# A change to a kernel

A Trainium2 kernel in Tile for eight cores. Each change is traced through the code before it is run; then its result is given, and at the end why.

## The reference

~~~python
import jax, jax.numpy as jnp
from jax import lax
import numpy as np
D_MODEL = 1024
BATCH = 1
SEQ = 1024
DEPTH = 1
CHUNK = 64
Q_BLOCK = 128
POOL_WIDTH = D_MODEL // 2
POOL_WINDOWS = (2, 4, 8, 16)
N_POOL_GROUPS = len(POOL_WINDOWS)
POOL_GROUP = POOL_WIDTH // N_POOL_GROUPS
SB_HEAD_DIM = 64
SB_HEADS = (D_MODEL // 2) // SB_HEAD_DIM
SB_WIDTH = SB_HEADS * SB_HEAD_DIM
IN_WIDTH = POOL_WIDTH + 3 * SB_WIDTH
N_BRANCHES = 2
D_FF = 4 * D_MODEL
RMS_EPS = 1e-6
kernel_name = "hybrid_pool_stickbreak_block"
def rmsnorm(x, gain):
    xf = x.astype(jnp.float32)
    y = xf * lax.rsqrt(jnp.mean(xf * xf, axis=-1, keepdims=True) + RMS_EPS)
    return (y * gain.astype(jnp.float32)).astype(x.dtype)
def multiscale_pool(u, w_pool_mix, pool_scale):
    S = u.shape[1]
    uf = u.astype(jnp.float32)
    cs = jnp.concatenate([jnp.zeros_like(uf[:, :1]), jnp.cumsum(uf, axis=1)], axis=1)
    hi = jnp.arange(S) + 1
    outs = []
    for g, w in enumerate(POOL_WINDOWS):
        c0, c1 = g * POOL_GROUP, (g + 1) * POOL_GROUP
        lo = jnp.maximum(hi - w, 0)
        csg = cs[:, :, c0:c1]
        win_sum = csg[:, hi] - csg[:, lo]
        count = (hi - lo).astype(jnp.float32)[None, :, None]
        pooled = win_sum / count - uf[:, :, c0:c1]
        outs.append(jnp.einsum('bsc,cd->bsd', pooled.astype(u.dtype), w_pool_mix[g]))
    y = jnp.concatenate(outs, axis=-1)
    return y * pool_scale
def stick_breaking_attention(q, k, v):
    S = q.shape[2]
    scale = SB_HEAD_DIM ** -0.5
    outs = []
    for blk in range(S // Q_BLOCK):
        t0, t1 = blk * Q_BLOCK, (blk + 1) * Q_BLOCK
        qb, kb, vb = q[:, :, t0:t1], k[:, :, :t1], v[:, :, :t1]
        z = jnp.einsum('bhqd,bhkd->bhqk', qb, kb).astype(jnp.float32) * scale
        mask = jnp.arange(t1)[None, :] < jnp.arange(t0, t1)[:, None]
        log_1mb = jnp.where(mask, jax.nn.log_sigmoid(-z), 0.0)
        tail = lax.cumsum(log_1mb, axis=3, reverse=True) - log_1mb
        attn = jnp.where(mask, jnp.exp(jax.nn.log_sigmoid(z) + tail), 0.0)
        outs.append(jnp.einsum('bhqk,bhkd->bhqd', attn.astype(vb.dtype), vb))
    return jnp.concatenate(outs, axis=2)
def setup_float32(seed: int = 0) -> dict:
    key = jax.random.key(0)
    ks = jax.random.split(key, 20)
    f32 = jnp.float32
    nrm = lambda k, shape, fan_in: jax.random.normal(k, shape, f32) * (fan_in ** -0.5)
    gain = lambda k, n: 1.0 + 0.02 * jax.random.normal(k, (n,), f32)
    return {
        "x": jax.random.normal(ks[0], (BATCH, SEQ, D_MODEL), f32),
        "g_pre_mix": gain(ks[1], D_MODEL),
        "w_in": nrm(ks[2], (D_MODEL, IN_WIDTH), D_MODEL),
        "w_pool_mix": nrm(ks[3], (N_POOL_GROUPS, POOL_GROUP, POOL_GROUP), POOL_GROUP),
        "pool_scale": gain(ks[4], POOL_WIDTH),
        "w_br_pool": nrm(ks[5], (POOL_WIDTH, D_MODEL), POOL_WIDTH),
        "w_br_sb": nrm(ks[6], (SB_WIDTH, D_MODEL), SB_WIDTH),
        "w_gate": nrm(ks[7], (D_MODEL, N_BRANCHES * D_MODEL), D_MODEL),
        "b_gate": 0.01 * jax.random.normal(ks[8], (N_BRANCHES * D_MODEL,), f32),
        "w_out": nrm(ks[9], (D_MODEL, D_MODEL), D_MODEL),
        "g_post_mix": gain(ks[10], D_MODEL),
        "g_pre_mlp": gain(ks[11], D_MODEL),
        "w_up": nrm(ks[12], (D_MODEL, D_FF), D_MODEL),
        "w_down": nrm(ks[13], (D_FF, D_MODEL), D_FF),
        "g_post_mlp": gain(ks[14], D_MODEL),
    }
def reference_float32(x, g_pre_mix, w_in, w_pool_mix, pool_scale, w_br_pool, w_br_sb,
              w_gate, b_gate, w_out, g_post_mix, g_pre_mlp, w_up, w_down, g_post_mlp):
    B, S, _ = x.shape
    for _layer in range(DEPTH):
        h = rmsnorm(x, g_pre_mix)
        proj = jnp.einsum('bsd,de->bse', h, w_in)
        u_pool = proj[..., :POOL_WIDTH]
        qkv = proj[..., POOL_WIDTH:].reshape(B, S, 3, SB_HEADS, SB_HEAD_DIM)
        q, k, v = (jnp.transpose(qkv[:, :, i], (0, 2, 1, 3)) for i in range(3))
        y_pool = jnp.einsum('bsc,cd->bsd', multiscale_pool(u_pool, w_pool_mix, pool_scale), w_br_pool)
        o_sb = stick_breaking_attention(q, k, v)
        o_sb = jnp.transpose(o_sb, (0, 2, 1, 3)).reshape(B, S, SB_WIDTH)
        y_sb = jnp.einsum('bsc,cd->bsd', o_sb, w_br_sb)
        gates = jax.nn.sigmoid(jnp.einsum('bsd,de->bse', h, w_gate) + b_gate)
        merged = gates[..., :D_MODEL] * y_pool + gates[..., D_MODEL:] * y_sb
        mix = jnp.einsum('bsd,de->bse', merged, w_out)
        x = x + rmsnorm(mix, g_post_mix)
        h2 = rmsnorm(x, g_pre_mlp)
        a = jnp.square(jax.nn.relu(jnp.einsum('bsd,df->bsf', h2, w_up)))
        ff = jnp.einsum('bsf,fd->bsd', a, w_down)
        x = x + rmsnorm(ff, g_post_mlp)
    return x
_drawn_inputs = setup_float32
def setup_float32(seed=0):
    import zlib
    import numpy as np
    out = dict(_drawn_inputs(seed))
    spreads = {}
    factors = {'g_pre_mix': 3.071,
     'pool_scale': 13.29,
     'b_gate': 23.428,
     'g_post_mix': 10.557,
     'g_pre_mlp': 37.414,
     'g_post_mlp': 60.537}
    for name, (base, spread) in spreads.items():
        noise = np.random.default_rng([zlib.crc32(name.encode()), seed]).standard_normal(out[name].shape)
        drawn = base * np.exp(spread * noise) if base else spread * noise
        out[name] = __import__('jax').numpy.asarray(drawn.astype(out[name].dtype))
    for name, factor in factors.items():
        out[name] = (out[name] * factor).astype(out[name].dtype)
    return out
def setup_inputs():
    return {k: jnp.asarray(v).astype(jnp.bfloat16) for k, v in setup_float32(0).items()}
def reference(**inputs):
    out = reference_float32(**{k: v.astype(jnp.float32) for k, v in inputs.items()})
    return jax.tree.map(lambda v: v.astype(jnp.bfloat16), out)
~~~

## The kernel

This version passes the check below.

~~~python
import functools
import ml_dtypes
import numpy as np
from concourse import bass, mybir
from concourse.libnrt import (
    TRN2_NUM_CORES_PER_NODE,
    PhysicalAddress,
    get_dma_mask_from_physical,
    logical_to_physical_core_id,
)
from concourse.kernels.custom_comms.operand import DstId, remote_transfer
BF = mybir.dt.bfloat16
FH = mybir.dt.float16
F32 = mybir.dt.float32
FR = mybir.dt.float32r
ACT = mybir.ActivationFunctionType
ALU = mybir.AluOpType
GROUPS = [list(range(8))]
NODE = TRN2_NUM_CORES_PER_NODE
EPS = 1e-6
WINDOWS = (2, 4, 8, 16)
def input_shard_spec():
    return {
        "w_up": (None, "hbm"),
        "w_down": ("hbm", None),
    }
@functools.cache
def _phys(node_id_4):
    return [logical_to_physical_core_id(lg, node_id_4, trn_type="TRN2") for lg in range(NODE)]
def _peers(arm):
    lg = arm.logical
    base = lg - lg % 8
    return _phys(arm.node_id_4)[base:base + 8], lg % 8
def _pick(mask, n, taken):
    es = [e for e in range(16) if (mask & ~taken) >> e & 1][:n]
    assert len(es) == n
    return sum(1 << e for e in es)
@functools.cache
def _spread(me, peers):
    masks = {p: get_dma_mask_from_physical(me, p) for p in peers}
    cross = 0xFFFF
    for m in masks.values():
        cross &= m
    out, taken = {}, 0
    for p in sorted(peers, key=lambda p: bin(masks[p]).count("1")):
        m = masks[p]
        if bin(m).count("1") == 16:
            m = m & ~cross
        out[p] = _pick(m, 2, taken)
        taken |= out[p]
    return out
@functools.cache
def _pair_plan(node_id_4):
    phys_of = [logical_to_physical_core_id(lg, node_id_4, trn_type="TRN2") for lg in range(NODE)]
    out = {}
    for lg, ps in enumerate(phys_of):
        pd = phys_of[lg ^ 1]
        out[ps] = (pd, get_dma_mask_from_physical(ps, pd))
    return out
def _bands():
    t = np.arange(128)
    d = t[None, :] - t[:, None]
    tab = np.zeros((8, 128, 3, 128), np.float32)
    for c in range(8):
        w = WINDOWS[c // 2]
        eye = (d == 0).astype(np.float32)
        near = ((d >= 0) & (d < w)).astype(np.float32)
        tab[c, :, 0] = near / w - eye
        tab[c, :, 1] = ((d + 128 < w) & (d + 128 >= 0)) / w
        tab[c, :, 2] = near / np.minimum(t + 1, w)[None, :] - eye
    return tab.astype(np.float16)
def kernel(tc, ins, outs):
    nc = tc.nc
    x2 = ins["x"][0]
    out = outs[0][0]
    eye = np.eye(128)
    ki, qi = np.arange(128)[:, None], np.arange(128)[None, :]
    c_id16 = nc.inline_tensor(eye.astype(np.float16), name="c_id16")
    cb = np.stack([eye, np.where(ki < qi, 0.0, -1e30)], 1).astype(ml_dtypes.bfloat16)
    c_b = nc.inline_tensor(np.ascontiguousarray(cb), name="c_b")
    tri = np.stack([-(ki >= qi).astype(np.float32), -np.ones((128, 128), np.float32), eye.astype(np.float32)], 1)
    c_tri = nc.inline_tensor(np.ascontiguousarray(tri), name="c_tri")
    c_band = nc.inline_tensor(_bands(), name="c_band")
    sp = nc.sync.partition_id()
    vp = nc.vector.partition_id()
    POOL = [mybir.EngineType.Pool]
    with (
        tc.sbuf_pool(name="const", bufs=1) as cp,
        tc.sbuf_pool(name="wts", bufs=1) as wp,
        tc.sbuf_pool(name="work", bufs=1) as wk,
        tc.sbuf_pool(name="rg", bufs=1) as rg,
        tc.tile_pool(name="psA", bufs=4, space=bass.MemoryType.PSUM) as psA,
        tc.tile_pool(name="psG", bufs=2, space=bass.MemoryType.PSUM) as psG,
        tc.tile_pool(name="psT", bufs=2, space=bass.MemoryType.PSUM) as psT,
    ):
        class Region:
            def __init__(self, base, size):
                self.base, self.size, self.at, self.tags = base, size, base, {}
            def tile(self, shape, dt, name, tag=None, bufs=1):
                n = int(np.prod(shape[1:])) * (2 if dt in (BF, FH) else 4)
                n = (n + 31) // 32 * 32
                if tag in self.tags:
                    off = self.tags[tag]
                else:
                    off = self.at
                    self.at += n * bufs
                    assert self.at <= self.base + self.size, (name, self.at - self.base, self.size)
                    if tag:
                        self.tags[tag] = off
                kw = dict(tag=tag) if tag else {}
                return rg.tile(list(shape), dt, name=name, offset=off, bufs=bufs, **kw)
            def again(self):
                return Region(self.base, self.size)
        KB = 1024
        early = Region(0, 48 * KB)
        attn = Region(48 * KB, 40 * KB - 256)
        gate = Region(88 * KB - 256, 32 * KB)
        def ps(dt=F32, shape=(128, 512)):
            return psA.tile(list(shape), dt, name="ps", tag="ps")
        def pg_(dt=F32, shape=(128, 512)):
            return psG.tile(list(shape), dt, name="pg", tag="pg")
        def psacc(dt=F32, shape=(128, 512)):
            return psT.tile(list(shape), dt, name="acc", tag="acc")
        cbt = cp.tile([128, 2, 128], BF, name="cbt")
        idb, mask = cbt[:, 0, :], cbt[:, 1, :]
        gpre = cp.tile([128, 8], BF, name="gpre")
        nc.scalar.dma_start(out=gpre[:], in_=ins["g_pre_mix"][:].rearrange("(k p) -> p k", p=128))
        id16 = cp.tile([128, 128], FH, name="id16")
        nc.scalar.dma_start(out=id16[:], in_=c_id16[:, :])
        nc.scalar.dma_start(out=cbt[:], in_=c_b[:, :, :])
        xb = []
        for j in range(4):
            t = early.tile([128, 1024], BF, name=f"xb{j}")
            nc.sync.dma_start(out=t[:], in_=x2[bass.ds((sp % 2) * 128 + 256 * j, 128), :])
            xb.append(t)
        wraw = early.tile([128, 8, 256], BF, name="wraw")
        for i in range(4):
            off = sp * 64 + (0 if i == 3 else 512 * (i + 1))
            nc.sync.dma_start(
                out=wraw[:, :, i * 64:(i + 1) * 64],
                in_=ins["w_in"][:, bass.ds(off, 64)].rearrange("(k p) c -> p k c", p=128),
            )
        xo = wk.tile([128, 1024], BF, name="xo")
        nc.sync.dma_start(out=xo[:], in_=x2[bass.ds(sp * 128, 128), :])
        trit = cp.tile([128, 3, 128], FR, name="trit")
        nc.sync.dma_start(out=trit[:].bitcast(F32), in_=c_tri[:, :, :])
        band = cp.tile([128, 3, 128], FH, name="band")
        nc.sync.dma_start(out=band[:], in_=c_band[bass.ds(sp, 1)].rearrange("o p a b -> p (o a) b"))
        bg = cp.tile([128, 16], BF, name="bg")
        psc = cp.tile([128, 4], BF, name="psc")
        gpl = cp.tile([128, 8], BF, name="gpl")
        qT = wk.tile([128, 1024], FH, name="qT")
        kT = wk.tile([128, 1024], FH, name="kT")
        order = mybir.DependencyInfo(mybir.DependencyClass.NoSync, mybir.DependencyReason.DATA)
        idle = cp.tile([128, 128], FH, name="idle")
        nc.gpsimd.memset(idle[:], 0.0)
        warm = psacc()
        def keep_warm(n, after=None):
            for _ in range(n):
                w_ = nc.tensor.matmul(warm[:, 0:128], lhsT=idle[:], rhs=idle[:], start=True, stop=True)
                if after is not None:
                    tc.add_manual_dep(w_.ins, after.ins.name, order, reason="between transposes")
        keep_warm(42)
        epsc = cp.tile([128, 2], F32, name="epsc")
        nc.gpsimd.memset(epsc[:, 0:1], EPS)
        nc.gpsimd.memset(epsc[:, 1:2], float(np.log(0.5)))
        def exchange(dst, body, total, sem=0):
            with tc.collective(replica_groups=GROUPS, shared_outs=[dst], sems=2) as cc:
                passed = cc.remote_sem_update_broadcast(cc.sems[1]).ins
                for arm in tc.SwitchCoreId(POOL, n=2 * NODE):
                    body(cc, arm)
                if total is not None:
                    cc.wait_inc(cc.sems[0], total, acquire=[dst])
                return cc.wait_inc(cc.sems[1], passed.remote_sem_inc(), acquire=[dst])
        def all_to_all(dst, src):
            def body(cc, arm):
                peers, me = _peers(arm)
                eng = _spread(int(arm) % NODE, tuple(peers))
                lo = 64 * (me % 2)
                cc.remote_dma_fused([
                    remote_transfer(dst_ids=[DstId(rid=arm.pa.rid, pnc=PhysicalAddress.from_phys(p).pnc)],
                                    dma_engine_mask=eng[p], remote_sem=cc.sems[0].sem,
                                    src=src[:, s, :], dst=dst[lo:lo + 64, me // 2, :])
                    for s, p in enumerate(peers)
                ])
            return exchange(dst[:], body, 16)
        def pair_send(dst, src):
            def body(cc, arm):
                pd, msk = _pair_plan(arm.node_id_4)[int(arm) % NODE]
                assert msk == 0xFFFF
                cc.remote_dma_fused([
                    remote_transfer(dst_ids=[DstId(rid=arm.pa.rid, pnc=PhysicalAddress.from_phys(pd).pnc)],
                                    dma_engine_mask=msk, remote_sem=cc.sems[0].sem, src=src, dst=dst)
                ])
            return exchange(dst, body, 16)
        gpre32 = cp.tile([128, 8], F32, name="gpre32")
        nc.gpsimd.tensor_copy(out=gpre32[:], in_=gpre[:])
        bg32 = cp.tile([128, 16], F32, name="bg32")
        psc32 = cp.tile([128, 4], F32, name="psc32")
        gpl32 = cp.tile([128, 8], F32, name="gpl32")
        nc.scalar.preload_act_table_set("natural_log_exp_and_others")
        nc.gpsimd.memset(qT[64:128, :], 0.0)
        nc.gpsimd.memset(kT[64:128, :], 0.0)
        wi = early.tile([128, 8, 256], FH, name="wi")
        hT = [early.tile([128, 2, 8, 128], FH, name=f"hT{j}") for j in range(4)]
        ssx = cp.tile([128, 5], F32, name="ssx")
        lnx = cp.tile([128, 5], F32, name="lnx")
        rsx = cp.tile([128, 5], F32, name="rsx")
        vu = wk.tile([128, 8, 128], FH, name="vu")
        op = wk.tile([128, 8, 128], FH, name="op")
        last = {}
        def chain(inst, eng):
            if eng in last:
                tc.add_manual_dep(inst.ins, last[eng].ins.name, order, reason="issue order")
            last[eng] = inst
            return inst
        def rstd(j, src):
            junk = early.tile([128, 1024], BF, name="junk", tag="junk", bufs=2)
            c = slice(j, j + 1)
            chain(nc.scalar.activation(out=junk[:], in_=src[:], func=ACT.Square, accum_out=ssx[:, c]), "a")
            chain(nc.scalar.activation(out=lnx[:, c], in_=ssx[:, c], func=ACT.Ln, scale=1.0 / 1024, bias=epsc[:, 0:1]), "a")
            return chain(nc.scalar.activation(out=rsx[:, c], in_=lnx[:, c], func=ACT.Exp, scale=-0.5), "a")
        def turn(j, src):
            xn = early.tile([128, 1024], FH, name=f"xn{j}")
            chain(nc.vector.tensor_scalar(out=xn[:], in0=src[:], scalar1=rsx[:, j:j + 1], scalar2=None, op0=ALU.mult), "v")
            pt = pg_(FH, (128, 8, 128))
            for k in range(8):
                t_ = nc.tensor.transpose(pt[:, k, :], xn[:, k * 128:(k + 1) * 128], id16[:])
            if j < 2:
                keep_warm(22, t_)
            return pt
        def evac(j, pt):
            chain(nc.vector.tensor_copy(out=hT[j][:, bass.ds(vp % 2, 1), :, :].rearrange("p o k c -> p (o k) c"), in_=pt[:]), "v")
        def wscale(lo, ks, eng):
            for k in ks:
                src, dst = wraw[:, k, lo:lo + 128], wi[:, k, lo:lo + 128]
                if eng == "a":
                    chain(nc.scalar.activation(out=dst, in_=src, func=ACT.Copy, scale=gpre32[:, k:k + 1]), "a")
                else:
                    chain(nc.vector.tensor_scalar(out=dst, in0=src, scalar1=gpre32[:, k:k + 1], scalar2=None, op0=ALU.mult), "v")
        def hold(dmas, gate_):
            for d in dmas:
                tc.add_manual_dep(d.ins, gate_.ins.name, mybir.DependencyInfo(mybir.DependencyClass.Sync, mybir.DependencyReason.DATA), reason="after the exchange")
        arrived = cp.tile([1, 4], FH, name="arrived")
        def project(g):
            cs, r2 = slice(g * 256, (g + 1) * 256), slice(2 * g, 2 * g + 2)
            pq = ps(F32, (128, 2, 128))
            for k in range(8):
                nc.tensor.matmul(pq[:], lhsT=wi[:, k, 0:128], rhs=hT[g][:, :, k, :], start=(k == 0), stop=(k == 7))
            nc.scalar.activation(out=qT[0:64, cs], in_=pq[0:64].rearrange("p a b -> p (a b)"), func=ACT.Copy, scale=0.125)
            nc.vector.tensor_copy(out=kT[0:64, cs], in_=pq[64:128].rearrange("p a b -> p (a b)"))
            pv = ps(F32, (128, 2, 128))
            for r in range(2):
                for k in range(8):
                    nc.tensor.matmul(pv[:, r, :], lhsT=hT[g][:, r, k, :], rhs=wi[:, k, 128:256], start=(k == 0), stop=(k == 7))
            nc.vector.tensor_copy(out=vu[:, r2, :], in_=pv[:])
        with tc.collective(replica_groups=GROUPS, shared_outs=[t[:] for t in hT], sems=5) as cc:
            passed = cc.remote_sem_update_broadcast(cc.sems[4]).ins
            def swap(js):
                for arm in tc.SwitchCoreId(POOL, n=2 * NODE):
                    pd, msk = _pair_plan(arm.node_id_4)[int(arm) % NODE]
                    half = arm.logical % 2
                    for j in js:
                        cc.remote_dma_fused([
                            remote_transfer(dst_ids=[DstId(rid=arm.pa.rid, pnc=PhysicalAddress.from_phys(pd).pnc)],
                                            dma_engine_mask=msk, remote_sem=cc.sems[j].sem,
                                            src=hT[j][:, half, :, :], dst=hT[j][:, half, :, :])
                        ])
                for j in js:
                    mark = cc.wait_inc(cc.sems[j], 16, acquire=[hT[j][:]])
                return mark
            rstd(0, xb[0])
            rstd(1, xb[1])
            evac(0, turn(0, xb[0]))
            pt = turn(1, xb[1])
            wscale(0, range(5), "v")
            evac(1, pt)
            mark = swap((0, 1))
            gatekeeper = nc.gpsimd.memset(arrived[:, 2:3], 0.0)
            tc.add_manual_dep(gatekeeper.ins, mark.ins.name, order, reason="behind the sends")
            small = [
                nc.sync.dma_start(out=bg[:], in_=ins["b_gate"][:].rearrange("(m p) -> p m", p=128)),
                nc.sync.dma_start(out=psc[:], in_=ins["pool_scale"][:].rearrange("(g p) -> p g", p=128)),
                nc.sync.dma_start(out=gpl[:], in_=ins["g_pre_mlp"][:].rearrange("(k p) -> p k", p=128)),
            ]
            hold(small, gatekeeper)
            rstd(2, xb[2])
            rstd(3, xb[3])
            wscale(128, range(8), "a")
            pt2, pt3 = turn(2, xb[2]), turn(3, xb[3])
            wscale(0, range(5, 8), "v")
            evac(2, pt2)
            evac(3, pt3)
            project(0)
            project(1)
            mark = swap((2, 3))
            cc.wait_inc(cc.sems[4], passed.remote_sem_inc(), acquire=[t[:] for t in hT])
        gatekeeper = nc.gpsimd.memset(arrived[:, 3:4], 0.0)
        tc.add_manual_dep(gatekeeper.ins, mark.ins.name, order, reason="behind the sends")
        project(2)
        project(3)
        e = rstd(4, xo)
        pt = turn(4, xo)
        hTo = wk.tile([128, 8, 128], FH, name="hTo")
        nc.vector.tensor_tensor(out=hTo[:], in0=pt[:], in1=gpre32[:].unsqueeze(2).to_broadcast([128, 8, 128]), op=ALU.mult)
        soft = nc.scalar.preload_act_table_set("softplus")
        tc.add_manual_dep(soft.ins, e.ins.name, order, reason="after the norms")
        def rows(tile, src, n, per):
            out_ = []
            for i in range(0, n, per):
                d = nc.sync.dma_start(
                    out=tile[:, i:i + per, :], in_=src[i * 128:(i + per) * 128, :].rearrange("(k p) c -> p k c", p=128)
                )
                out_.append(d)
            return out_
        early_held = []
        wg = gate.tile([128, 8, 2048], BF, name="wg")
        for i in range(8):
            early_held.append(nc.sync.dma_start(
                out=wg[:, :, i * 256:(i + 1) * 256],
                in_=ins["w_gate"][:, i * 256:(i + 1) * 256].rearrange("(k p) c -> p k c", p=128),
            ))
        wmix = wp.tile([128, 4, 128], BF, name="wmix")
        early_held.append(nc.sync.dma_start(out=wmix[:], in_=ins["w_pool_mix"][:, :, :].rearrange("g p d -> p g d")))
        wbp = wp.tile([128, 4, 1024], BF, name="wbp")
        early_held += rows(wbp, ins["w_br_pool"], 4, 2)
        wbs = wp.tile([128, 4, 1024], BF, name="wbs")
        early_held += rows(wbs, ins["w_br_sb"], 4, 2)
        wo = wp.tile([128, 8, 1024], BF, name="wo")
        early_held += rows(wo, ins["w_out"], 8, 2)
        hold(early_held, gatekeeper)
        nc.gpsimd.tensor_copy(out=bg32[:], in_=bg[:])
        nc.gpsimd.tensor_copy(out=psc32[:], in_=psc[:])
        nc.gpsimd.tensor_copy(out=gpl32[:], in_=gpl[:])
        for h in range(2):
            pp = ps(F32, (128, 4, 128))
            for r in range(4):
                b = 4 * h + r
                nc.tensor.matmul(pp[:, r, :], lhsT=vu[:, b, :], rhs=band[:, 2 if b == 0 else 0, :], start=True, stop=(b == 0))
                if b:
                    nc.tensor.matmul(pp[:, r, :], lhsT=vu[:, b - 1, :], rhs=band[:, 1, :], start=False, stop=True)
            nc.vector.tensor_copy(out=op[64:128, 4 * h:4 * h + 4, :], in_=pp[64:128])
        poR = wk.tile([128, 4, 128], FH, name="poR")
        all_to_all(poR, op[64:128])
        def zmat(pz, j, q0, n, diag, last):
            nc.tensor.matmul(pz[:, 0:n], lhsT=kT[:, j * 128:(j + 1) * 128], rhs=qT[:, q0:q0 + n], start=True, stop=False if (diag or not last) else True, skip_group_check=True)
            if diag:
                nc.tensor.matmul(pz[:, 0:128], lhsT=idb, rhs=mask, start=False, stop=last, skip_group_check=True)
        blocks = []
        for h in range(2):
            for j in range(4 * h + 3, -1, -1):
                q0 = max(128 * j, 512 * h)
                blocks.append((h, j, q0, 512 * (h + 1) - q0, j >= 4 * h))
        L, S = {}, {}
        for h, j, q0, n, diag in blocks:
            pz = ps()
            zmat(pz, j, q0, n, diag, True)
            lp = attn.tile([128, n], FR, name=f"L{h}_{j}")
            a = nc.scalar.activation(out=lp[:], in_=pz[:, 0:n], func=ACT.Softplus)
            tc.add_manual_dep(a.ins, soft.ins.name, order, reason="table first")
            L[h, j] = lp
            if j > 0:
                fresh = 128 if diag else 0
                if n == fresh:
                    S[h, j] = lp
                    continue
                s = attn.tile([128, n], FR, name=f"S{h}_{j}")
                if fresh:
                    nc.vector.tensor_copy(out=s[:, 0:128], in_=lp[:, 0:128].bitcast(F32))
                prev = S[h, j + 1]
                nc.vector.tensor_tensor(out=s[:, fresh:n], in0=lp[:, fresh:n].bitcast(F32), in1=prev[:, :].bitcast(F32), op=ALU.add)
                S[h, j] = s
        for h in range(2):
            po = psacc()
            nj = 4 * h + 4
            for j in range(nj):
                q0 = max(128 * j, 512 * h)
                n = 512 * (h + 1) - q0
                diag = j >= 4 * h
                pz = ps()
                zmat(pz, j, q0, n, diag, False)
                lastblk = j == nj - 1
                nc.tensor.matmul(pz[:, 0:n], lhsT=trit[:, 0, :], rhs=L[h, j][:], start=False, stop=lastblk, skip_group_check=True)
                if not lastblk:
                    fresh = 128 if diag else 0
                    nc.tensor.matmul(pz[:, fresh:n], lhsT=trit[:, 1, :], rhs=S[h, j + 1][:], start=False, stop=True, skip_group_check=True)
                at = attn.tile([128, 512], FH, name="at", tag="at", bufs=4)
                nc.scalar.activation(out=at[:, 0:n], in_=pz[:, 0:n], func=ACT.Exp)
                c0 = q0 - 512 * h
                av = nc.tensor.matmul(po[:, c0:512], lhsT=vu[:, j, :], rhs=at[:, 0:n], start=(j == 0), stop=lastblk, skip_group_check=True)
            nc.vector.tensor_copy(out=op[0:64, 4 * h:4 * h + 4, :], in_=po[0:64, :].rearrange("p (a b) -> p a b", a=4))
        oR = wk.tile([128, 4, 128], FH, name="oR")
        mark = all_to_all(oR, op[0:64])
        tg = wk.tile([128, 16, 128], F32, name="tg")
        bgh = cp.tile([128, 16], F32, name="bgh")
        nc.vector.tensor_scalar(out=bgh[:], in0=bg32[:], scalar1=0.5, scalar2=None, op0=ALU.mult)
        def gates(c):
            pg = (ps if c == 1 else pg_)(F32, (128, 4, 128))
            for m in range(4):
                mm = c * 4 + m
                for k in range(8):
                    last_gate = nc.tensor.matmul(pg[:, m, :], lhsT=wg[:, k, mm * 128:(mm + 1) * 128], rhs=hTo[:, k, :], start=(k == 0), stop=(k == 7))
            for m in range(4):
                mm = c * 4 + m
                t = nc.scalar.activation(out=tg[:, mm, :], in_=pg[:, m, :], func=ACT.Tanh, scale=0.5, bias=bgh[:, mm:mm + 1])
            return t, last_gate
        mp = wk.tile([128, 8, 128], F32, name="mp")
        gates(0)
        pm = psacc(F32, (128, 4, 128))
        for g in range(4):
            mm_ = nc.tensor.matmul(pm[:, g, :], lhsT=wmix[:, g, :], rhs=poR[:, g, :], start=True, stop=True)
            tc.add_manual_dep(mm_.ins, av.ins.name, order, reason="after attention")
        ym = wk.tile([128, 4, 128], FH, name="ym")
        nc.vector.tensor_tensor(out=ym[:], in0=pm[:], in1=psc32[:].unsqueeze(2).to_broadcast([128, 4, 128]), op=ALU.mult)
        gates(1)
        for c in range(2):
            py = ps(F32, (128, 4, 128))
            for m in range(4):
                mm = c * 4 + m
                for g in range(4):
                    nc.tensor.matmul(py[:, m, :], lhsT=wbp[:, g, mm * 128:(mm + 1) * 128], rhs=ym[:, g, :], start=(g == 0), stop=(g == 3))
            sl = slice(c * 4, (c + 1) * 4)
            nc.vector.scalar_tensor_tensor(out=mp[:, sl, :], in0=tg[:, sl, :], scalar=1.0, in1=py[:], op0=ALU.add, op1=ALU.mult)
        for c in range(2, 4):
            tanh, last_gate = gates(c)
        table = nc.scalar.preload_act_table_set("natural_log_exp_and_others")
        tc.add_manual_dep(table.ins, tanh.ins.name, order, reason="after the last tanh")
        early2 = early.again()
        gate2 = gate.again()
        attn2 = attn.again()
        gatekeeper = nc.gpsimd.memset(arrived[:, 0:1], 0.0)
        tc.add_manual_dep(gatekeeper.ins, mark.ins.name, order, reason="behind the sends")
        held = []
        gpm = cp.tile([128, 1024], BF, name="gpm")
        held.append(nc.sync.dma_start(out=gpm[:], in_=ins["g_post_mix"][:].partition_broadcast(128)))
        gpo = cp.tile([128, 1024], BF, name="gpo")
        held.append(nc.sync.dma_start(out=gpo[:], in_=ins["g_post_mlp"][:].partition_broadcast(128)))
        wu = early2.tile([128, 8, 2048], BF, name="wu")
        wd = attn2.tile([128, 16, 1024], BF, name="wd")
        for i in range(8):
            held.append(nc.sync.dma_start(
                out=wu[:, :, i * 256:(i + 1) * 256],
                in_=ins["w_up"][:, i * 256:(i + 1) * 256].rearrange("(k p) c -> p k c", p=128),
            ))
        held += rows(wd, ins["w_down"], 6, 1)
        hold(held, gatekeeper)
        def wd_rest():
            return [nc.sync.dma_start(out=wd[:, i, :], in_=ins["w_down"][i * 128:(i + 1) * 128, :]) for i in range(6, 16)]
        mT = wk.tile([128, 8, 128], FH, name="mT")
        ms = early2.tile([128, 8, 128], F32, name="ms")
        for c in range(2):
            py = ps(F32, (128, 4, 128))
            for m in range(4):
                mm = c * 4 + m
                for g in range(4):
                    mm_ = nc.tensor.matmul(py[:, m, :], lhsT=wbs[:, g, mm * 128:(mm + 1) * 128], rhs=oR[:, g, :], start=(g == 0), stop=(g == 3))
                    tc.add_manual_dep(mm_.ins, last_gate.ins.name, order, reason="after the gates")
            sl = slice(c * 4, (c + 1) * 4)
            nc.vector.scalar_tensor_tensor(out=ms[:, sl, :], in0=tg[:, 8 + c * 4:8 + (c + 1) * 4, :], scalar=1.0, in1=py[:], op0=ALU.add, op1=ALU.mult)
            nc.vector.tensor_tensor(out=mT[:, sl, :], in0=ms[:, sl, :], in1=mp[:, sl, :], op=ALU.add)
        pmx = [psacc(), psacc()]
        for half in range(2):
          for n in range(2):
            for m in range(4 * half, 4 * half + 4):
                nc.tensor.matmul(pmx[n][:], lhsT=mT[:, m, :], rhs=wo[:, m, n * 512:(n + 1) * 512], start=(m == 0), stop=(m == 7))
        stat = cp.tile([128, 16], F32, name="stat")
        def sq(i, p):
            jk = gate2.tile([128, 512], F32, name="jk", tag="jk", bufs=2)
            a = nc.scalar.activation(out=jk[:], in_=p, func=ACT.Square, accum_out=stat[:, i:i + 1])
            tc.add_manual_dep(a.ins, table.ins.name, order, reason="table first")
        tm = gate2.tile([128, 1024], FH, name="tm")
        x1 = gate2.tile([128, 1024], F32, name="x1")
        h2T = gate2.tile([128, 8, 128], BF, name="h2T")
        dgs = gate2.tile([128, 128], FH, name="dgs")
        for n in range(2):
            sl = slice(n * 512, (n + 1) * 512)
            sq(n, pmx[n][:])
            nc.vector.tensor_tensor(out=tm[:, sl], in0=pmx[n][:], in1=gpm[:, sl], op=ALU.mult)
            if n == 0:
                nc.vector.tensor_scalar(out=stat[:, 2:3], in0=stat[:, 0:1], scalar1=0.25 / 1024, scalar2=EPS, op0=ALU.mult, op1=ALU.add)
        hps = [pg_(F32, (128, 4, 128)) for n in range(2)]
        for k in range(8):
            nc.tensor.matmul(hps[k // 4][:, k % 4, :], lhsT=xo[:, k * 128:(k + 1) * 128], rhs=idb, start=(k % 4 == 0), stop=False, skip_group_check=True)
        nc.scalar.activation(out=stat[:, 3:4], in_=stat[:, 1:2], func=ACT.Ln, scale=0.25 / 1024, bias=stat[:, 2:3])
        nc.scalar.activation(out=stat[:, 4:5], in_=stat[:, 3:4], func=ACT.Exp, scale=-0.5, bias=epsc[:, 1:2])
        nc.vector.tensor_scalar(out=dgs[:], in0=id16[:], scalar1=stat[:, 4:5], scalar2=None, op0=ALU.mult)
        for k in range(8):
            nc.tensor.matmul(hps[k // 4][:, k % 4, :], lhsT=tm[:, k * 128:(k + 1) * 128], rhs=dgs[:], start=False, stop=(k % 4 == 3), skip_group_check=True)
        for k in range(4):
            nc.scalar.activation(out=h2T[:, k, :], in_=hps[0][:, k, :], func=ACT.Copy, scale=gpl32[:, k:k + 1])
        turned = nc.vector.tensor_tensor(out=h2T[:, 4:8, :], in0=hps[1][:], in1=gpl32[:, 4:8].unsqueeze(2).to_broadcast([128, 4, 128]), op=ALU.mult)
        h2P = gate2.tile([128, 8, 128], BF, name="h2P")
        mark = pair_send(h2P[:], h2T[:])
        gatekeeper = nc.gpsimd.memset(arrived[:, 1:2], 0.0)
        tc.add_manual_dep(gatekeeper.ins, mark.ins.name, order, reason="behind the sends")
        hold(wd_rest(), gatekeeper)
        for n in range(2):
            sl = slice(n * 512, (n + 1) * 512)
            xs = nc.vector.scalar_tensor_tensor(out=x1[:, sl], in0=tm[:, sl], scalar=stat[:, 4:5], in1=xo[:, sl], op0=ALU.mult, op1=ALU.add)
            tc.add_manual_dep(xs.ins, turned.ins.name, order, reason="later")
            sq(5 + n, x1[:, sl])
        nc.vector.tensor_tensor(out=stat[:, 7:8], in0=stat[:, 5:6], in1=stat[:, 6:7], op=ALU.add)
        nc.scalar.activation(out=stat[:, 8:9], in_=stat[:, 7:8], func=ACT.Ln, scale=1.0 / 1024, bias=epsc[:, 0:1])
        nc.scalar.activation(out=stat[:, 9:10], in_=stat[:, 8:9], func=ACT.Exp, scale=-2.0)
        nc.vector.tensor_scalar(out=stat[:, 9:10], in0=stat[:, 9:10], scalar1=1.0 / 1024, scalar2=None, op0=ALU.mult)
        nc.vector.tensor_scalar(out=stat[:, 10:11], in0=stat[:, 8:9], scalar1=-1.0, scalar2=None, op0=ALU.mult)
        aT = gate2.tile([128, 2, 16, 128], BF, name="aT")
        for w, src in ((0, h2T), (1, h2P)):
            for c in range(4):
                pa_ = ps(F32, (128, 4, 128))
                for m in range(4):
                    mm = c * 4 + m
                    for k in range(8):
                        nc.tensor.matmul(pa_[:, m, :], lhsT=wu[:, k, mm * 128:(mm + 1) * 128], rhs=src[:, k, :], start=(k == 0), stop=(k == 7))
                ar = early2.tile([128, 4, 128], F32, name="ar", tag="ar", bufs=2)
                nc.scalar.activation(out=ar[:], in_=pa_[:], func=ACT.Relu)
                nc.vector.tensor_tensor(out=aT[:, w, c * 4:(c + 1) * 4, :], in0=ar[:], in1=ar[:], op=ALU.mult)
        snd = early2.tile([128, 1024], FR, name="snd")
        rcv = attn2.tile([128, 1024], FR, name="rcv")
        halves = [wk.tile([128, 8, 256], BF, name=f"part{n}") for n in range(4)]
        t2 = gate2.tile([128, 1024], F32, name="t2")
        for w in (1, 0):
            for n in range(2):
                sl = slice(n * 512, (n + 1) * 512)
                p = psacc()
                for m in range(16):
                    nc.tensor.matmul(p[:], lhsT=aT[:, w, m, :], rhs=wd[:, m, sl], start=(m == 0), stop=(m == 15 and w == 1))
                if w == 1:
                    nc.vector.tensor_copy(out=snd[:, sl], in_=p[:])
                else:
                    nc.tensor.matmul(p[:], lhsT=trit[:, 2, :], rhs=rcv[:, sl], start=False, stop=True)
                    sq(11 + n, p[:])
                    nc.vector.tensor_tensor(out=t2[:, sl], in0=p[:], in1=gpo[:, sl], op=ALU.mult)
                    if n == 0:
                        nc.vector.tensor_scalar(out=stat[:, 13:14], in0=stat[:, 11:12], scalar1=stat[:, 9:10], scalar2=EPS, op0=ALU.mult, op1=ALU.add)
            if w == 1:
                pair_send(rcv[:], snd[:])
        nc.scalar.activation(out=stat[:, 14:15], in_=stat[:, 12:13], func=ACT.Ln, scale=stat[:, 9:10], bias=stat[:, 13:14])
        nc.scalar.activation(out=stat[:, 15:16], in_=stat[:, 14:15], func=ACT.Exp, scale=-0.5, bias=stat[:, 10:11])
        res = wk.tile([128, 1024], BF, name="res")
        for n in range(4):
            sl = slice(n * 256, (n + 1) * 256)
            nc.vector.scalar_tensor_tensor(out=res[:, sl], in0=t2[:, sl], scalar=stat[:, 15:16], in1=x1[:, sl], op0=ALU.mult, op1=ALU.add)
        view = out.rearrange("(r p) f -> p r f", p=128)
        with tc.collective(replica_groups=GROUPS, shared_outs=[h[:] for h in halves], sems=5) as cc:
            passed = cc.remote_sem_update_broadcast(cc.sems[4]).ins
            for arm in tc.SwitchCoreId(POOL + [mybir.EngineType.SP], n=2 * NODE):
                peers, me = _peers(arm)
                if me:
                    for n in range(4):
                        cc.remote_dma_fused([
                            remote_transfer(dst_ids=[DstId(rid=arm.pa.rid, pnc=PhysicalAddress.from_phys(peers[0]).pnc)],
                                            dma_engine_mask=get_dma_mask_from_physical(peers[me], peers[0]), remote_sem=cc.sems[n].sem,
                                            src=res[:, n * 256:(n + 1) * 256], dst=halves[n][:, me, :])
                        ])
                else:
                    nc.sync.dma_start(out=out[0:128, :], in_=res[:])
                    got = sum(bin(get_dma_mask_from_physical(p, peers[0])).count("1") for p in peers[1:])
                    for n in range(4):
                        cc.wait_inc(cc.sems[n], got, acquire=[halves[n][:]])
                        nc.sync.dma_start(out=view[:, 1:8, n * 256:(n + 1) * 256], in_=halves[n][:, 1:8, :])
            cc.wait_inc(cc.sems[4], passed.remote_sem_inc(), acquire=[h[:] for h in halves])
~~~

## The check

Each version is built for the chip and then run in the instruction-level simulator with its race detector on. The run must end, and the outputs must be finite and agree with the reference within bounds. A version can fail by a data race, a semaphore race, a deadlock, NaN or inf, wrong values, a read of memory that it has not written, or a refusal by the build. The simulator fills memory that was never written with NaN and refuses most reads of bytes that still belong to an earlier tile. Tile gives a tile its slot at its first write; tiles of one tag take their slots in the order in which the code first writes them, while other ready work may be reordered; a deadlock over slots is found when the kernel is built.

## Change 1, to the kernel above

~~~diff
--- before.py
+++ after.py
@@ -76,7 +76,7 @@
     eye = np.eye(128)
     ki, qi = np.arange(128)[:, None], np.arange(128)[None, :]
     c_id16 = nc.inline_tensor(eye.astype(np.float16), name="c_id16")
-    cb = np.stack([eye, np.where(ki < qi, 0.0, -1e30)], 1).astype(ml_dtypes.bfloat16)
+    cb = np.stack([eye, np.where(ki < qi, 3e38, 0.0), np.where(ki < qi, 3e38, -1e30)], 1).astype(ml_dtypes.bfloat16)
     c_b = nc.inline_tensor(np.ascontiguousarray(cb), name="c_b")
     tri = np.stack([-(ki >= qi).astype(np.float32), -np.ones((128, 128), np.float32), eye.astype(np.float32)], 1)
     c_tri = nc.inline_tensor(np.ascontiguousarray(tri), name="c_tri")
@@ -121,8 +121,8 @@
             return psG.tile(list(shape), dt, name="pg", tag="pg")
         def psacc(dt=F32, shape=(128, 512)):
             return psT.tile(list(shape), dt, name="acc", tag="acc")
-        cbt = cp.tile([128, 2, 128], BF, name="cbt")
-        idb, mask = cbt[:, 0, :], cbt[:, 1, :]
+        cbt = cp.tile([128, 3, 128], BF, name="cbt")
+        idb, keep, mask = cbt[:, 0, :], cbt[:, 1, :], cbt[:, 2, :]
         gpre = cp.tile([128, 8], BF, name="gpre")
         nc.scalar.dma_start(out=gpre[:], in_=ins["g_pre_mix"][:].rearrange("(k p) -> p k", p=128))
         id16 = cp.tile([128, 128], FH, name="id16")
@@ -305,9 +305,9 @@
         nc.vector.tensor_tensor(out=hTo[:], in0=pt[:], in1=gpre32[:].unsqueeze(2).to_broadcast([128, 8, 128]), op=ALU.mult)
         soft = nc.scalar.preload_act_table_set("softplus")
         tc.add_manual_dep(soft.ins, e.ins.name, order, reason="after the norms")
-        def rows(tile, src, n, per):
+        def rows(tile, src, lo, hi, per):
             out_ = []
-            for i in range(0, n, per):
+            for i in range(lo, hi, per):
                 d = nc.sync.dma_start(
                     out=tile[:, i:i + per, :], in_=src[i * 128:(i + per) * 128, :].rearrange("(k p) c -> p k c", p=128)
                 )
@@ -323,11 +323,11 @@
         wmix = wp.tile([128, 4, 128], BF, name="wmix")
         early_held.append(nc.sync.dma_start(out=wmix[:], in_=ins["w_pool_mix"][:, :, :].rearrange("g p d -> p g d")))
         wbp = wp.tile([128, 4, 1024], BF, name="wbp")
-        early_held += rows(wbp, ins["w_br_pool"], 4, 2)
+        early_held += rows(wbp, ins["w_br_pool"], 0, 4, 2)
         wbs = wp.tile([128, 4, 1024], BF, name="wbs")
-        early_held += rows(wbs, ins["w_br_sb"], 4, 2)
+        early_held += rows(wbs, ins["w_br_sb"], 0, 4, 2)
         wo = wp.tile([128, 8, 1024], BF, name="wo")
-        early_held += rows(wo, ins["w_out"], 8, 2)
+        early_held += rows(wo, ins["w_out"], 0, 4, 2)
         hold(early_held, gatekeeper)
         nc.gpsimd.tensor_copy(out=bg32[:], in_=bg[:])
         nc.gpsimd.tensor_copy(out=psc32[:], in_=psc[:])
@@ -342,52 +342,69 @@
             nc.vector.tensor_copy(out=op[64:128, 4 * h:4 * h + 4, :], in_=pp[64:128])
         poR = wk.tile([128, 4, 128], FH, name="poR")
         all_to_all(poR, op[64:128])
-        def zmat(pz, j, q0, n, diag, last):
-            nc.tensor.matmul(pz[:, 0:n], lhsT=kT[:, j * 128:(j + 1) * 128], rhs=qT[:, q0:q0 + n], start=True, stop=False if (diag or not last) else True, skip_group_check=True)
-            if diag:
-                nc.tensor.matmul(pz[:, 0:128], lhsT=idb, rhs=mask, start=False, stop=last, skip_group_check=True)
-        blocks = []
+        def zmat(pz, j, q0, n, first):
+            nc.tensor.matmul(pz, lhsT=kT[:, j * 128:(j + 1) * 128], rhs=qT[:, q0:q0 + n], start=first, stop=True, skip_group_check=True)
+        def span(h, j):
+            q0 = max(128 * j, 512 * h)
+            return q0, 512 * (h + 1) - q0, j >= 4 * h
+        L, S, Z = {}, {}, {}
+        pair = psacc()
         for h in range(2):
             for j in range(4 * h + 3, -1, -1):
-                q0 = max(128 * j, 512 * h)
-                blocks.append((h, j, q0, 512 * (h + 1) - q0, j >= 4 * h))
-        L, S = {}, {}
-        for h, j, q0, n, diag in blocks:
-            pz = ps()
-            zmat(pz, j, q0, n, diag, True)
-            lp = attn.tile([128, n], FR, name=f"L{h}_{j}")
-            a = nc.scalar.activation(out=lp[:], in_=pz[:, 0:n], func=ACT.Softplus)
-            tc.add_manual_dep(a.ins, soft.ins.name, order, reason="table first")
-            L[h, j] = lp
-            if j > 0:
+                q0, n, diag = span(h, j)
+                if h == 0 and j % 2:
+                    pz, first = pair[:, (0 if j == 3 else 128):][:, 0:n], j == 3
+                else:
+                    pz, first = ps()[:, 0:n], True
+                zmat(pz, j, q0, n, first)
+                if (h == 0 and j % 2) or (h == 1 and j < 4):
+                    Z[h, j] = pz
+                lp = attn.tile([128, n], FR, name=f"L{h}_{j}")
+                a = nc.scalar.activation(out=lp[:], in_=pz, func=ACT.Softplus)
+                tc.add_manual_dep(a.ins, soft.ins.name, order, reason="table first")
+                if diag:
+                    nc.vector.tensor_tensor(out=lp[:, 0:128], in0=lp[:, 0:128].bitcast(F32), in1=keep, op=ALU.min)
+                L[h, j] = lp
+                if j > 0:
+                    fresh = 128 if diag else 0
+                    if n == fresh:
+                        S[h, j] = lp
+                        continue
+                    s = attn.tile([128, n], FR, name=f"S{h}_{j}")
+                    if fresh:
+                        nc.vector.tensor_copy(out=s[:, 0:128], in_=lp[:, 0:128].bitcast(F32))
+                    prev = S[h, j + 1]
+                    nc.vector.tensor_tensor(out=s[:, fresh:n], in0=lp[:, fresh:n].bitcast(F32), in1=prev[:, :].bitcast(F32), op=ALU.add)
+                    S[h, j] = s
+        def weights(h, j):
+            q0, n, diag = span(h, j)
+            pz = Z.get((h, j))
+            if pz is None:
+                pz = ps()[:, 0:n]
+                zmat(pz, j, q0, n, True)
+            nc.tensor.matmul(pz, lhsT=trit[:, 0, :], rhs=L[h, j][:], start=False, stop=True, skip_group_check=True)
+            if j < 4 * h + 3:
                 fresh = 128 if diag else 0
-                if n == fresh:
-                    S[h, j] = lp
-                    continue
-                s = attn.tile([128, n], FR, name=f"S{h}_{j}")
-                if fresh:
-                    nc.vector.tensor_copy(out=s[:, 0:128], in_=lp[:, 0:128].bitcast(F32))
-                prev = S[h, j + 1]
-                nc.vector.tensor_tensor(out=s[:, fresh:n], in0=lp[:, fresh:n].bitcast(F32), in1=prev[:, :].bitcast(F32), op=ALU.add)
-                S[h, j] = s
-        for h in range(2):
-            po = psacc()
-            nj = 4 * h + 4
-            for j in range(nj):
-                q0 = max(128 * j, 512 * h)
-                n = 512 * (h + 1) - q0
-                diag = j >= 4 * h
-                pz = ps()
-                zmat(pz, j, q0, n, diag, False)
-                lastblk = j == nj - 1
-                nc.tensor.matmul(pz[:, 0:n], lhsT=trit[:, 0, :], rhs=L[h, j][:], start=False, stop=lastblk, skip_group_check=True)
-                if not lastblk:
-                    fresh = 128 if diag else 0
-                    nc.tensor.matmul(pz[:, fresh:n], lhsT=trit[:, 1, :], rhs=S[h, j + 1][:], start=False, stop=True, skip_group_check=True)
-                at = attn.tile([128, 512], FH, name="at", tag="at", bufs=4)
-                nc.scalar.activation(out=at[:, 0:n], in_=pz[:, 0:n], func=ACT.Exp)
-                c0 = q0 - 512 * h
-                av = nc.tensor.matmul(po[:, c0:512], lhsT=vu[:, j, :], rhs=at[:, 0:n], start=(j == 0), stop=lastblk, skip_group_check=True)
+                nc.tensor.matmul(pz[:, fresh:n], lhsT=trit[:, 1, :], rhs=S[h, j + 1][:], start=False, stop=True, skip_group_check=True)
+            if diag:
+                nc.vector.tensor_tensor(out=pz[:, 0:128], in0=pz[:, 0:128], in1=mask, op=ALU.min)
+            at = attn.tile([128, 512], FH, name="at", tag="at", bufs=5)
+            nc.scalar.activation(out=at[:, 0:n], in_=pz, func=ACT.Exp)
+            return at
+        def values(h, j, at, po):
+            q0, n, diag = span(h, j)
+            return nc.tensor.matmul(po[:, q0 - 512 * h:512], lhsT=vu[:, j, :], rhs=at[:, 0:n], start=(j == 0), stop=(j == 4 * h + 3), skip_group_check=True)
+        po = psacc()
+        for h, js in ((1, range(8)), (0, (3, 1, 0, 2))):
+            ats = {}
+            for j in js:
+                ats[j] = weights(h, j)
+                if h == 1:
+                    values(h, j, ats[j], po)
+            if h == 0:
+                po = psacc()
+                for j in range(4):
+                    av = values(h, j, ats[j], po)
             nc.vector.tensor_copy(out=op[0:64, 4 * h:4 * h + 4, :], in_=po[0:64, :].rearrange("p (a b) -> p a b", a=4))
         oR = wk.tile([128, 4, 128], FH, name="oR")
         mark = all_to_all(oR, op[0:64])
@@ -430,11 +447,10 @@
         attn2 = attn.again()
         gatekeeper = nc.gpsimd.memset(arrived[:, 0:1], 0.0)
         tc.add_manual_dep(gatekeeper.ins, mark.ins.name, order, reason="behind the sends")
-        held = []
+        held = rows(wo, ins["w_out"], 4, 8, 2)
         gpm = cp.tile([128, 1024], BF, name="gpm")
         held.append(nc.sync.dma_start(out=gpm[:], in_=ins["g_post_mix"][:].partition_broadcast(128)))
         gpo = cp.tile([128, 1024], BF, name="gpo")
-        held.append(nc.sync.dma_start(out=gpo[:], in_=ins["g_post_mlp"][:].partition_broadcast(128)))
         wu = early2.tile([128, 8, 2048], BF, name="wu")
         wd = attn2.tile([128, 16, 1024], BF, name="wd")
         for i in range(8):
@@ -442,10 +458,10 @@
                 out=wu[:, :, i * 256:(i + 1) * 256],
                 in_=ins["w_up"][:, i * 256:(i + 1) * 256].rearrange("(k p) c -> p k c", p=128),
             ))
-        held += rows(wd, ins["w_down"], 6, 1)
+        held += rows(wd, ins["w_down"], 0, 4, 1)
         hold(held, gatekeeper)
         def wd_rest():
-            return [nc.sync.dma_start(out=wd[:, i, :], in_=ins["w_down"][i * 128:(i + 1) * 128, :]) for i in range(6, 16)]
+            return rows(wd, ins["w_down"], 4, 16, 1) + [nc.sync.dma_start(out=gpo[:], in_=ins["g_post_mlp"][:].partition_broadcast(128))]
         mT = wk.tile([128, 8, 128], FH, name="mT")
         ms = early2.tile([128, 8, 128], F32, name="ms")
         for c in range(2):
~~~

### Trace

**Step 1. The diff in order.**
- `cb` stacks three planes: identity, `keep` (3e38 / 0), `mask` (3e38 / -1e30). `cbt` grows to [128, 3, 128] BF.
- `rows` takes `lo, hi`. `wo` loads chunks 0-3 early and 4-7 in the later `held` list.
- Attention: `zmat` loses its mask matmul and takes `first`. h=0 with odd j goes into `pair`, an "acc" bank; Z keeps `pair` parts and the "ps" tiles of h=1, j<4.
- Diagonal masking becomes two VectorE `min` operations, one on `lp` and one on `pz` in PSUM.
- h=1 now runs first, h=0 in order 3, 1, 0, 2. `at` gets `bufs=5`.
- `gpo` and `wd` chunks 4 and 5 move into `wd_rest`.

**Step 2. Constants.** `np.stack(..., 1)` gives [128, 3, 128], and the names take planes 0, 1, 2 in that order. 3e38 is below the bf16 maximum, so it stays finite. `ki` is the partition (key), `qi` the column (query), as before.

**Step 3. SBUF in bytes per partition.**
- rg ends at 90112 - 256 + 32768 = 122624.
- wts: 1024 + 8192 + 8192 + 16384 = 33792.
- work: six tiles of 2048 (`xo, qT, kT, vu, op, hTo`) = 12288; `poR, oR` 2048; `tg` 8192; `mp` 4096; `mT` 2048; four `part` tiles 16384; `res` 2048. Sum 47104.
- const: `cbt` 768, `trit` 1536, `band` 768, `id16` and `idle` 512, `gpm` and `gpo` 4096, `bg32, bgh, stat` 192, twelve small ones at 32 = 384 (`gpre, bg, psc, gpl, epsc, gpre32, psc32, gpl32, ssx, lnx, rsx, arrived`). Sum 8256.
- Total 211776 against about 208 KiB, so about 1216 remain. Any small builder constants are not printed.

**Step 4. The attn region.** L: h=0 has 128+256+384+512 = 1280 columns, h=1 has 1280+2048 = 3328; 4608 × 4 = 18432. S: h=0 256+384; h=1 256+384+512+3·512 = 2688; 3328 × 4 = 13312. `at`: 5 × 1024 = 5120. The sum is 36864, under 40704. `attn2` is 32768 + 4096 = 36864, also inside.

**Step 5. Does `pair` hold two blocks correctly?** (0,3): q0=384, n=128, columns 0:128, `first` True. (0,1): q0=128, n=384, columns 128:512, `first` False. The Trainium skill's PSUM page says that a start clears the written bits of the whole bank, and a matmul without it overwrites where a bit is clear. So (0,1) overwrites and sets its bits, and (0,3) keeps its data and bits, provided (0,3) goes first. Could the scheduler swap them, since the columns are disjoint? Softplus of (0,3) reads the same bank of the same tile on another engine, and same-bank accesses of two engines in a tensor are serialized. That places matmul (0,3), its Softplus, then matmul (0,1).

**Step 6. Accumulating after a stop.** `zmat` ends with `stop=True`; later `trit[:, 0, :]` is added with `start=False`. The stop flag has no observable effect, as the same page states, and the bits stay set. Softplus only reads. Thus Z[1,0..3] and both parts of `pair` are added to. All these calls carry `skip_group_check=True`.

**Step 7. "ps" slots (4).** The first loop writes (0,2), (0,0), (1,7)…(1,0): ten tiles. The last four, (1,3), (1,2), (1,1), (1,0), stay live and fill all slots. Is a fifth wanted before one frees? `weights(1,0)` to `weights(1,3)` take Z; the next `ps()` is in `weights(1,4)`, whose predecessors end in Exp reads of all four. Earlier tiles (1,7)…(1,4) are freed by their own Softplus. No cycle arises. For h=0, `weights(0,0)` and `(0,2)` take a fresh tile and recompute z with start True.

**Step 8. "acc" slots (2).** Order: `warm`, `pair`, po of h=1, po of h=0, `pm`. The h=1 po takes `warm`'s slot; `warm`'s last matmul is in `turn(1)`. The h=0 po is first written at `values(0, 0)`, after `weights(0,3)` and `weights(0,1)` finished with `pair`. It can also use h=1's slot after its copy. `pm` waits for the last access of an earlier tile, which does not depend on it. There is no cycle.

**Step 9. `at` slots.** h=0 holds four tiles (3, 1, 0, 2) before any `values`; five slots exist, and the h=1 tiles are consumed by their own matmuls at once. Four would be live together, so this does not block.

**Step 10. Masking arithmetic.** Softplus is non-negative, so `min` with 0 gives exactly 0 for masked keys; with 3e38 it keeps the value. This happens before `S[h, j] = lp`, the copy to `s[:, 0:128]` and any matmul on L. In `weights`, `min(pz, -1e30)` follows both additions; Exp then gives 0. z and the sums are finite, so no NaN enters.

**Step 11. Are the new VectorE operands legal?** `in0` and `out` are fp32 PSUM, `mask` is SBUF: one PSUM tensor input, a 4-byte write. For `keep` both inputs are in SBUF and start at partition 0, so they share a quadrant. `out` is FR, so the float32r matmul reads a float32r-written tile.

**Step 12. Bank conflicts on `pair`.** `weights(0,3)` has a PE add, a DVE min and an ACT Exp; `weights(0,1)` then adds in the same bank. All lie in one tile, so the bank ordering covers them. Shapes: `pz[:, 128:384]` is 256 wide, as is `S[0,2]`.

**Step 13. `values`.** h=1, j=0 covers columns 0:512 with start True; j=7 covers 384:512. h=0 runs j=0 first in `for j in range(4)`, though `ats` was filled in another order. The copy after each pass uses that pass's `po` and `4 * h`. `av` is the last value matmul, so the "after attention" edge still points to the end.

**Step 14. Moved loads.** `rows(wo, ..., 4, 8, 2)` writes chunks 4-5 and 6-7 before `pmx` reads them in program order; with 0-3 that makes all eight. `wd` 0-3 plus 4-15 makes sixteen. `gpo` is written in `wd_rest()`, traced before `t2` reads it. Every `rows` call has the new arguments. Each gatekeeper stands behind the sends of an earlier exchange that needs none of the bytes this gatekeeper holds back.

**Step 15. Forecast.** No fault follows from the lines. The riskiest new access is matmul (0,1) without start in `pair`; `first = j == 3` together with the Softplus read on the same bank closes it. The residue is the SBUF margin of about 1216 bytes and unprinted builder checks. A pass is expected.

Verdict before the run: it passes the check (chance of passing: 86 in 100).

### Result

The version passed the check.

## Why change 1 passed

A near version produced NaN or inf:

~~~text
concourse.bass_interp.WorkerFailure: Worker process crashed during simulation: 1 (exit code 1), 2 (exit code 1), 3 (exit code 1), 4 (exit code 1), 5 (exit code 1), 6 (exit code 1), 7 (exit code 1), 8 (exit code 1)
Worker 1 raised bass_rust.NonfiniteError: at_1920 has 1001 nonfinite elements, 6.109619140625%
(The other workers' errors are in this exception's `raised`, and on stderr.)
~~~

From that version to this one:

~~~diff
--- before.py
+++ after.py
@@ -77,5 +77,5 @@
     ki, qi = np.arange(128)[:, None], np.arange(128)[None, :]
     c_id16 = nc.inline_tensor(eye.astype(np.float16), name="c_id16")
-    cb = np.stack([eye, np.where(ki < qi, 3e38, 0.0)], 1).astype(ml_dtypes.bfloat16)
+    cb = np.stack([eye, np.where(ki < qi, 3e38, 0.0), np.where(ki < qi, 3e38, -1e30)], 1).astype(ml_dtypes.bfloat16)
     c_b = nc.inline_tensor(np.ascontiguousarray(cb), name="c_b")
     tri = np.stack([-(ki >= qi).astype(np.float32), -np.ones((128, 128), np.float32), eye.astype(np.float32)], 1)
@@ -122,6 +122,6 @@
         def psacc(dt=F32, shape=(128, 512)):
             return psT.tile(list(shape), dt, name="acc", tag="acc")
-        cbt = cp.tile([128, 2, 128], BF, name="cbt")
-        idb, mask = cbt[:, 0, :], cbt[:, 1, :]
+        cbt = cp.tile([128, 3, 128], BF, name="cbt")
+        idb, keep, mask = cbt[:, 0, :], cbt[:, 1, :], cbt[:, 2, :]
         gpre = cp.tile([128, 8], BF, name="gpre")
         nc.scalar.dma_start(out=gpre[:], in_=ins["g_pre_mix"][:].rearrange("(k p) -> p k", p=128))
@@ -348,6 +348,4 @@
             q0 = max(128 * j, 512 * h)
             return q0, 512 * (h + 1) - q0, j >= 4 * h
-        def cut(t):
-            nc.vector.tensor_tensor(out=t[:, 0:128], in0=t[:, 0:128].bitcast(F32) if t.dtype == FR else t[:, 0:128], in1=mask, op=ALU.min)
         L, S, Z = {}, {}, {}
         pair = psacc()
@@ -366,5 +364,5 @@
                 tc.add_manual_dep(a.ins, soft.ins.name, order, reason="table first")
                 if diag:
-                    cut(lp)
+                    nc.vector.tensor_tensor(out=lp[:, 0:128], in0=lp[:, 0:128].bitcast(F32), in1=keep, op=ALU.min)
                 L[h, j] = lp
                 if j > 0:
@@ -389,8 +387,8 @@
                 fresh = 128 if diag else 0
                 nc.tensor.matmul(pz[:, fresh:n], lhsT=trit[:, 1, :], rhs=S[h, j + 1][:], start=False, stop=True, skip_group_check=True)
+            if diag:
+                nc.vector.tensor_tensor(out=pz[:, 0:128], in0=pz[:, 0:128], in1=mask, op=ALU.min)
             at = attn.tile([128, 512], FH, name="at", tag="at", bufs=5)
             nc.scalar.activation(out=at[:, 0:n], in_=pz, func=ACT.Exp)
-            if diag:
-                cut(at)
             return at
         def values(h, j, at, po):
~~~

The easiest place to break is the masked half of a diagonal block. There `lp` has been cut to 0 for every key at or after the query, so `trit[:, 0, :]` subtracts nothing and `pz` stays at raw z. `at` is `FH`, and fp16 overflows above about 65504, which is z above 11.09.

With `g_pre_mix` scaled by 3.071, q and k have a spread near 3.07, so z has one near 9.4. About 12% of scores exceed 11.09. Infinities in the masked half would then make up about 6% of a 128×128 block. The message gives 1001, and 1001/16384 is exactly 6.109619140625%. So 128×128 elements were judged: likely the view `cut(at)` reads, or the Exp output of a block with n = 128. The message does not say which block.

The near version ran Exp first and `cut(at)` after it. Its min with 0 would likely still have given 0, but the run stops at a nonfinite element. This version runs `in1=mask, op=ALU.min` on `pz` before Exp, with -1e30 in the masked half, so Exp gives 0. Kept entries need no clamp: `pz` is z minus softplus(z) minus later terms, never above 0 up to rounding, so Exp stays near or below 1.

The deciding rules are fp16's range, from the code's `FH`, and the finiteness check in the message.

The trace in hindsight. The forecast was right. Step 10 decided it: `min(pz, -1e30)` comes before Exp. It argued only from finite z and sums, and named neither the fp16 limit of `at` nor the bound of 0 on kept entries, so it did not see how near the order was to failing.

Step 3 is false in its sum: it leaves out `ym`, a `wk` tile of [128, 4, 128] FH, which takes 1024 bytes per partition. The work pool is 48128 and the total 212800, so fewer than 200 bytes remain under about 208 KiB, not 1216; Step 15 repeats the wrong margin. The kernel still fits, so the forecast stands. Recounted: 36864 in the attn region, ten "ps" tiles in the first loop, four live `at` tiles in five slots.

Step 3 left unprinted builder constants open, and the pass settles that the kernel fits. It also settles, in the simulator, the start-less second write into `pair` and, at the build, the slot order. Chip behaviour is not run.

To carry over. When a mask moves from an additive term before an exponential to a min, check that the min stands before the exponential and bound the unmasked argument against the output dtype: fp16 overflows above about 11.09.
